# A change to a kernel

A Trainium2 kernel in Tile. Each change is traced through the code before it is run; then its result is given, and at the end why.

## The inputs

From the reference program:

~~~python
D_MODEL = 1024
BATCH = 1
SEQ = 2048
DEPTH = 1
D_MIX = D_MODEL
HEAD_DIM = 64
D_CONV = D_MIX // 4
CONV_GROUPS = D_CONV // HEAD_DIM
D_SGU = D_MIX // 4
SGU_HEADS = D_SGU // HEAD_DIM
D_SB = D_MIX - D_CONV - D_SGU
SB_HEADS = D_SB // HEAD_DIM
D_IN = 2 * D_CONV + 2 * D_SGU + 3 * D_SB
CONV_K = 31
CHUNK = 128
Q_BLOCK = 128
FFN_CONV_K = 3
D_FF = ((8 * D_MODEL // 3 + 127) // 128) * 128
EPS = 1e-6
kernel_name = "hybrid_conv_sgu_stickbreak_block"
_first_inputs = setup_inputs
_narrow_inputs = setup_inputs
~~~

The reference program's inputs, by name, type and shape:

~~~text
x: float32 [1, 2048, 1024]
g_mix: float32 [1, 1024]
w_in: float32 [1, 1024, 2560]
conv_w: float32 [1, 31, 256]
conv_b: float32 [1, 256]
conv_ln_g: float32 [1, 256]
conv_ln_b: float32 [1, 256]
sgu_ln_g: float32 [1, 256]
sgu_ln_b: float32 [1, 256]
sgu_w: float32 [1, 4, 128, 128]
sgu_b: float32 [1, 4, 128]
g_out: float32 [1, 1024]
w_out: float32 [1, 1024, 1024]
g_ffn: float32 [1, 1024]
w_up: float32 [1, 1024, 5632]
ffn_conv_w: float32 [1, 3, 5632]
ffn_conv_b: float32 [1, 5632]
w_down: float32 [1, 2816, 1024]
g_final: float32 [1024]
~~~

## The kernel

This version passes the check below. Parts that the changes do not touch are left out, as marked.

~~~python
from contextlib import ExitStack
import concourse.bass as bass
import concourse.tile as tile
from concourse import mybir
from concourse.masks import make_identity
from concourse._compat import with_exitstack
F32 = mybir.dt.float32
F32R = mybir.dt.float32r
AF = mybir.ActivationFunctionType
ALU = mybir.AluOpType
PSUM = bass.MemoryType.PSUM
DRAM = bass.MemoryType.DRAM
P = 128
EPS = 1e-6
@with_exitstack
def kernel_body(
    ctx: ExitStack,
    tc: tile.TileContext,
    x: bass.AP,
    g_mix: bass.AP,
    w_in: bass.AP,
    conv_w: bass.AP,
# ... lines 23 to 38 left out
):
    nc = tc.nc
    V, G, A, T = nc.vector, nc.gpsimd, nc.scalar, nc.tensor
    S, D = x.shape[1], x.shape[2]
    KD = D // P
    HALF = S // 2
    NTH = HALF // P
    CONV_K = conv_w.shape[1]
    HALO = CONV_K - 1
    D_FF = w_down.shape[1]
    NF = D_FF // P
    NPAIR = 4
    NKB = S // P
    NQ = S // 512
    KH = KD // 2
# ... lines 54 to 59 left out
    cpool = ctx.enter_context(tc.tile_pool(name="cpool", bufs=1))
    dpool = ctx.enter_context(tc.tile_pool(name="dpool", bufs=1, space=DRAM))
    qh_d = dpool.tile([NPAIR, P, S], F32R, tag="qh_d", name="qh_d")
    ql_d = dpool.tile([NPAIR, P, S], F32R, tag="ql_d", name="ql_d")
    kh_d = dpool.tile([NPAIR, P, S], F32R, tag="kh_d", name="kh_d")
    kl_d = dpool.tile([NPAIR, P, S], F32R, tag="kl_d", name="kl_d")
    v_d = dpool.tile([NKB, P, NPAIR * 256], F32R, tag="v_d", name="v_d")
    vr_d = dpool.tile([S + 1, NPAIR * P], F32, tag="vr_d", name="vr_d")
    yh_d = dpool.tile([8, P, S], F32R, tag="yh_d", name="yh_d")
    yl_d = dpool.tile([8, P, S], F32R, tag="yl_d", name="yl_d")
    x1_d = dpool.tile([NKB, P, D], F32, tag="x1_d", name="x1_d")
    NFH = NF // 2
    s_d = dpool.tile([2, 7, NFH, P, 512], F32, tag="s_d", name="s_d")
    wd_d = dpool.tile([4, P, NFH, 512], F32, tag="wd_d", name="wd_d")
    hc_d = dpool.tile([2, 7, 4, P, 512], F32, tag="hc_d", name="hc_d")
    def dma32(dst, src):
        nc.sync.dma_start(dst.bitcast(F32), src.bitcast(F32))
    ident = cpool.tile([P, P], F32, tag="ident", name="ident")
    mhalf = cpool.tile([P, 16], F32, tag="mhalf", name="mhalf")
    ones = cpool.tile([P, 1], F32, tag="ones", name="ones")
    vec1 = cpool.tile([P, 92], F32, tag="vec1", name="vec1")
    vec2 = cpool.tile([P, 176], F32, tag="vec2", name="vec2")
    vend = cpool.tile([P, NPAIR, NKB], F32, tag="vend", name="vend")
# ... lines 83 to 87 left out
    sgub_c = vec1[:, 88:92]
    def rstd(dst, ms, tmp):
        V.tensor_scalar(tmp, ms, EPS, None, op0=ALU.add)
        G.tensor_tensor(dst, tmp, mhalf[:, : ms.shape[-1]], op=ALU.pow)
    def mm3(ps, lh, ll, rh, rl, start, stop):
        T.matmul(ps, lh, rh, start=start, stop=False)
        T.matmul(ps, lh, rl, start=False, stop=False)
        T.matmul(ps, ll, rh, start=False, stop=stop)
    def split_pool(hi, lo, src):
        A.copy(hi, src)
        G.tensor_tensor(lo, src, hi, op=ALU.subtract)
    cl, cr = ExitStack(), ExitStack()
    def pool(stack, name, bufs, side="left", space=None):
        kw = {"space": space} if space is not None else {}
        return stack.enter_context(
            tc.tile_pool(name=name, bufs=bufs, side=side, reuse_waits="tile", **kw)
        )
    gp = pool(cl, "gp", 1)
    ep = pool(cl, "ep", 2)
    bp = pool(cl, "bp", 4)
    sp = pool(cl, "sp", 4)
    xp = pool(cl, "xp", 4)
    tp = pool(cl, "tp", 2, space=PSUM)
    cvp = pool(cl, "cvp", 1, space=PSUM)
    hp = pool(cr, "hp", 2, "right")
    wp = pool(cr, "wp", 5, "right")
    rp = pool(cr, "rp", 2, "right")
    bt = pool(cr, "bt", 1, "right", space=PSUM)
    pj = pool(cr, "pj", 3, "right", space=PSUM)
    wst_h = gp.tile([P, 4, P], F32R, tag="wst_h", name="wst_h")
    wst_l = gp.tile([P, 4, P], F32R, tag="wst_l", name="wst_l")
    glu = gp.tile([P, 2, HALO + HALF], F32, tag="glu", name="glu")
    lnc = [gp.tile([P, 256], F32, tag=f"ln{n}", name=f"ln{n}") for n in range(4)]
    clng, clnb, slng, slnb = lnc
    def constants():
        make_identity(nc, ident)
        V.memset(mhalf, -0.5)
        V.memset(ones, 1.0)
        z1 = bp.tile([1, NPAIR * P], F32, tag="b4", name="z1")
        V.memset(z1, 0.0)
        nc.sync.dma_start(vr_d[0:1], z1)
        r1 = bp.tile([92, P], F32, tag="b4", name="r1")
# ... lines 130 to 134 left out
        pt = bt.tile([P, 512], F32, tag="bt", name="pt1")
        T.transpose(pt[:, :92], r1, ident[:92, :92])
        V.tensor_copy(vec1, pt[:, :92])
    def ffn_constants():
        for h in range(2):
            r_ = bp.tile([88, P], F32, tag="b4", name="r_")
# ... lines 141 to 151 left out
            pt = bt.tile([P, 512], F32, tag="bt", name="pt2")
            T.transpose(pt[:, :88], r_, ident[:88, :88])
            V.tensor_copy(vec2[:, 88 * h : 88 * h + 88], pt[:, :88])
    def branch_constants():
        for t_, src in zip(lnc, (conv_ln_g, conv_ln_b, sgu_ln_g, sgu_ln_b)):
            nc.sync.dma_start(t_, src[0].partition_broadcast(P))
        wsr = bp.tile([P, 4, P], F32, tag="b4", name="wsr")
        nc.sync.dma_start(wsr, sgu_w[0].rearrange("h t s -> t h s"))
        wsm = bp.tile([P, 4, P], F32, tag="b4", name="wsm")
# ... lines 161 to 165 left out
        pt = bt.tile([P, 512], F32, tag="bt", name="ptw")
# ... lines 167 to 173 left out
    def load_x(hf, ch):
        hs = []
        for j in range(4):
            xi = xp.tile([P, D], F32, tag="xi", name="xi")
            nc.sync.dma_start(xi, xt[hf * NTH + ch * 4 + j])
            hs.append(xi)
        return hs
    def norm_x(hs):
        for xi in hs:
            junk = bp.tile([P, D], F32, tag="b4", name="junk")
            ms = sp.tile([P, 1], F32, tag="ms", name="ms")
            A.activation(junk, xi, AF.Square, scale=1.0 / 32.0, accum_out=ms)
            tm = sp.tile([P, 1], F32, tag="tm", name="tm")
            r = sp.tile([P, 1], F32, tag="r", name="r")
            rstd(r, ms, tm)
            V.tensor_scalar(xi, xi, r, None, op0=ALU.mult)
    def transpose_x(hs):
        hi = hp.tile([P, KD, 512], F32R, tag="hTh", name="hTh")
        lo = hp.tile([P, KD, 512], F32R, tag="hTl", name="hTl")
        for k in range(KD):
            pt = tp.tile([P, 512], F32, tag="tp", name="ptn")
            for j in range(4):
                T.transpose(
                    pt[:, j * P : (j + 1) * P], hs[j][:, k * P : (k + 1) * P], ident
                )
            A.mul(hi[:, k, :], pt, gmix_c[:, k : k + 1])
            V.scalar_tensor_tensor(
                lo[:, k, :], pt, gmix_c[:, k : k + 1], hi[:, k, :],
                op0=ALU.mult, op1=ALU.subtract,
            )
        return hi, lo
    def load_w(c0):
        his, los = [], []
        for j in range(KH):
            raw = rp.tile([P, 2, 512], F32, tag="raw", name="raw")
            nc.sync.dma_start(raw, w_in_r[:, 2 * j : 2 * j + 2, c0 : c0 + 512])
            wh = wp.tile([P, 2, 512], F32R, tag="wh", name="wh")
            wl = wp.tile([P, 2, 512], F32R, tag="wl", name="wl")
            split_pool(wh, wl, raw)
            his.append(wh)
            los.append(wl)
        return his, los
    def proj_t(w, ct, h):
        ps = pj.tile([P, 512], F32, tag="pj", name="pjt")
        cs = slice(ct * P, (ct + 1) * P)
        for k in range(KD):
            mm3(
                ps, w[0][k // 2][:, k % 2, cs], w[1][k // 2][:, k % 2, cs],
                h[0][:, k, :], h[1][:, k, :], k == 0, k == KD - 1,
            )
        return ps
    def proj_d(w, h, jj):
        ps = pj.tile([P, 512], F32, tag="pj", name="pjd")
        ts_ = slice(jj * P, (jj + 1) * P)
        for k in range(KD):
            mm3(
                ps, h[0][:, k, ts_], h[1][:, k, ts_],
                w[0][k // 2][:, k % 2, :], w[1][k // 2][:, k % 2, :],
                k == 0, k == KD - 1,
            )
        return ps
    def layernorm(dst, src, gb, bb, eng):
        mv = sp.tile([P, 4, 2], F32, tag="mv", name="mv")
        for j in range(4):
            st = sp.tile([P, 6], F32, tag="st", name="st")
            V.bn_stats(st, src[:, j, :])
            V.bn_aggr(mv[:, j, :], st)
        tm = sp.tile([P, 4], F32, tag="tm4", name="tm4")
        rs = sp.tile([P, 4], F32, tag="rs4", name="rs4")
# ... lines 243 to 254 left out
    def branch_rms(y):
        ms = sp.tile([P, 4], F32, tag="ms4", name="ms4")
        for j in range(4):
            jk = bp.tile([P, 256], F32, tag="jk", name="jk", bufs=1)
            A.activation(
                jk, y[:, j, :], AF.Square, scale=1.0 / 16.0, accum_out=ms[:, j : j + 1]
            )
        tm = sp.tile([P, 4], F32, tag="tm4", name="tm4b")
        rs = sp.tile([P, 4], F32, tag="rs4", name="rs4b")
        rstd(rs, ms, tm)
        for j in range(4):
            V.tensor_scalar(y[:, j, :], y[:, j, :], rs[:, j : j + 1], None, op0=ALU.mult)
    def store_t(src, row0, tok0):
        for t in range(2):
            pt = bt.tile([P, 512], F32, tag="bt", name="pst")
# ... lines 270 to 274 left out
            yh = ep.tile([P, 512], F32R, tag="eh", name="yh")
            yl = ep.tile([P, 512], F32R, tag="el", name="yl")
# ... lines 277 to 282 left out
    def conv_steps(cvs):
        for t in range(2):
            cv = gp.tile([P, HALF], F32, tag="cv", name="cv", bufs=2)
            cvs.append(cv)
            pc = cvp.tile([P, HALF], F32, tag="pc", name="pc")
# ... lines 288 to 299 left out
    def advance(gen, n):
        for _ in range(n):
            next(gen, None)
    def branch_a_tail(cvs, hf, q4):
        xc = bp.tile([P, 4, 256], F32, tag="b4", name="xc")
        for j2 in range(2):
            pt = bt.tile([P, 2, 256], F32, tag="bt", name="pta")
# ... lines 307 to 314 left out
        ya = bp.tile([P, 4, 256], F32, tag="b4", name="ya")
# ... lines 316 to 321 left out
    def branch_b_norm(uv):
        vn = uv[:, :, 256:512]
        layernorm(vn, vn, slng, slnb, G)
        vh = bp.tile([P, 4, 4, 64], F32R, tag="b4", name="vh")
        vl = bp.tile([P, 4, 4, 64], F32R, tag="b4", name="vl")
        vnv = vn.rearrange("p n (h d) -> p h n d", h=4)
        split_pool(vh, vl, vnv)
        return vh, vl
    def branch_b_tail(uv, vh, vl, hf, q4):
        yb = bp.tile([P, 4, 256], F32, tag="b4", name="yb")
        for h0 in (0, 2):
            pm = pj.tile([P, 2, 4, 64], F32, tag="pj", name="pm")
# ... lines 334 to 353 left out
    norm_x(xs)
    hT.append(transpose_x(xs))
    later = []
    def after(n, fn):
        later.append([n, fn])
    def tick():
        for e in list(later):
            e[0] -= 1
            if e[0] <= 0:
                later.remove(e)
                e[1]()
    def v_steps(vs, vp, n):
        G.tensor_tensor(vp, vp, vs, op=ALU.subtract)
        vt = ep.tile([P, NPAIR, 4, 64], F32R, tag="vt", name="vt", bufs=2)
        dv = vp.rearrange("p (a b d) -> p a b d", a=NPAIR, b=2)
        A.copy(vt[:, :, 0:4:3, :], dv)
        for b in range(2):
            G.tensor_tensor(
                vt[:, :, 1 + b, :], dv[:, :, b, :], vt[:, :, 3 * b, :],
                op=ALU.subtract,
            )
        dma32(v_d[n], vt.rearrange("p a b d -> p (a b d)"))
    for hf in range(2):
        for ch in range(2):
            for t in range(2):
                pg = proj_t(w, 2 + t, hT[ch])
                sg = ep.tile([P, 512], F32, tag="sg", name="sg", bufs=1)
                A.activation(sg, pg, AF.Sigmoid)
                pv = proj_t(w, t, hT[ch])
                V.tensor_tensor(
                    glu[:, t, HALO + ch * 512 : HALO + (ch + 1) * 512], pv, sg,
                    op=ALU.mult,
                )
                tick()
# ... lines 388 to 394 left out
        for q4 in range(2):
            uv = bp.tile([P, 4, 512], F32, tag="uv", name="uv", bufs=2)
            for j in range(4):
                ps = proj_d(w, hT[q4], j)
                A.activation(uv[:, j, :], ps, AF.Gelu)
                advance(conv, 2)
                tick()
            uvs.append((uv, *branch_b_norm(uv)))
        for c0, hd, ld in ((1536, kh_d, kl_d), (1024, qh_d, ql_d)):
            w = load_w(c0)
            for ct in range(NPAIR):
                for ch in range(2):
                    ps = proj_t(w, ct, hT[ch])
                    eh = ep.tile([P, 512], F32R, tag="eh", name="eh")
                    el = ep.tile([P, 512], F32R, tag="el", name="el")
                    A.copy(eh, ps)
                    V.tensor_tensor(el, ps, eh, op=ALU.subtract)
                    t0 = hf * HALF + ch * 512
                    dma32(hd[ct, :, t0 : t0 + 512], eh)
                    dma32(ld[ct, :, t0 : t0 + 512], el)
                    advance(conv, 2 if c0 == 1536 else 3)
                    tick()
                    if c0 == 1536 and ct in (0, 2) and ch == 1:
                        after(4, branch_b_tail(*uvs[ct // 2], hf, ct // 2))
        w = load_w(2048)
        nxt = []
        for j in range(NTH):
            if hf == 0 and j == 2:
                xs = load_x(1, 0)
                norm_x(xs)
            if hf == 0 and j == 4:
                nxt.append(transpose_x(xs))
                xs = load_x(1, 1)
                norm_x(xs)
            ps = proj_d(w, hT[j // 4], j % 4)
            n = hf * NTH + j
            vs = ep.tile([P, 512], F32, tag="eh", name="vs")
            vp = ep.tile([P, 512], F32, tag="el", name="vp")
            A.copy(vs, ps)
            nc.sync.dma_start(vr_d[1 + n * P : 1 + (n + 1) * P], vs)
            nc.sync.dma_start(vp, vr_d[n * P : (n + 1) * P])
# ... lines 436 to 444 left out
        if hf == 0:
            w = load_w(0)
            nxt.append(transpose_x(xs))
            hT = nxt
    def load_q(tiles, qs, pr):
        qA, qB = tiles
        t_s = slice(qs * 512, (qs + 1) * 512)
        dma32(qA[0:64], qh_d[pr, 0:64, t_s])
        dma32(qA[64:128], ql_d[pr, 0:64, t_s])
        dma32(qB[0:64], ql_d[pr, 64:128, t_s])
        dma32(qB[64:128], qh_d[pr, 64:128, t_s])
        return tiles
    def load_kv(tiles, kc, pr):
        kA, kB, lA, lB, vv = tiles
        k_s = slice(kc * 512, (kc + 1) * 512)
        for hd, th_, tl_ in ((0, kA, lA), (1, kB, lB)):
            hr = slice(64 * hd, 64 * hd + 64)
            for r in (slice(0, 64), slice(64, 128)):
                dma32(th_[r], kh_d[pr, hr, k_s])
                dma32(tl_[r], kl_d[pr, hr, k_s])
        dma32(
            vv,
            v_d[kc * 4 : kc * 4 + 4, :, pr * 256 : (pr + 1) * 256].rearrange(
                "n p c -> p n c"
            ),
        )
        return tiles
    pre = [
        xp.tile([P, D], F32R, tag="xi", name=f"pre{i}").rearrange("p (a c) -> p a c", a=2)
        for i in range(4)
    ]
    first_q = load_q((pre[0][:, 0, :], pre[0][:, 1, :]), 0, 0)
    first_kv = load_kv(
        (
            pre[1][:, 0, :], pre[1][:, 1, :], pre[2][:, 0, :], pre[2][:, 1, :],
            pre[3].rearrange("p a (n c) -> p (a n) c", c=256),
        ),
        0, 0,
    )
    while later:
        tick()
    cr.close()
    cr = ExitStack()
    kv = pool(cr, "kv", 2, "right")
    ap_ = pool(cr, "ap", 1, "right")
    tp2 = pool(cr, "tp2", 3, "right")
    co = ExitStack()
    opp = pool(co, "opp", 2, "right", space=PSUM)
    zp = pool(cr, "zp", 2, "right", space=PSUM)
    cl.close()
    cl = ExitStack()
    wo = pool(cl, "wo", 1)
    yc = pool(cl, "yc", 2)
    yb_ = pool(cl, "yb_", 2)
    xo = pool(cl, "xo", 2)
    atp = pool(cl, "atp", 2, space=PSUM)
    otp = pool(cl, "otp", 2, space=PSUM)
    mask = ap_.tile([P, 512], F32, tag="mask", name="mask")
    G.memset(mask[:, : 512 - P], 0.0)
    G.memset(mask[:, 512 - P :], 1.0)
    G.affine_select(
        out=mask[:, 512 - P :], in_=mask[:, 512 - P :], pattern=[[1, P]],
        compare_op=ALU.is_ge, fill=0.0, base=0, channel_multiplier=-1,
    )
    ch = ExitStack()
    wo0 = pool(ch, "wo0", 1)
    gffn_b = xo.tile([P, D], F32, tag="gffn_b", name="gffn_b", bufs=1)
    wo_h, wo_l = [], []
    def load_wo(f):
        raw = xo.tile([P, D], F32, tag="xo", name="rawo", bufs=3)
        nc.sync.dma_start(raw, w_out_r[f])
        pl = wo0 if f < 4 else wo
        wh = pl.tile([P, D], F32R, tag=f"woh{f}", name=f"woh{f}")
        wl = pl.tile([P, D], F32R, tag=f"wol{f}", name=f"wol{f}")
        split_pool(wh, wl, raw)
        wo_h.append(wh)
        wo_l.append(wl)
    def down_blocks():
        for f in range(NFH):
            r0 = xo.tile([P, D], F32, tag="wd0", name="wd0", bufs=1)
            r1 = xo.tile([P, D], F32, tag="wd1", name="wd1", bufs=1)
# ... lines 526 to 528 left out
            t3 = xo.tile([P, 512], F32, tag="t3", name="wd3", bufs=1)
# ... lines 530 to 536 left out
    def store_blocks(n, he, ho, eng):
# ... lines 538 to 543 left out
        t3 = xo.tile([P, 512], F32, tag="t3", name="t3", bufs=1)
# ... lines 545 to 552 left out
    def load_y(n, g, kept):
        ts_ = slice(n * P, (n + 1) * P)
        t = [yb_.tile([P, 4, P], F32R, tag=n_, name=n_, bufs=4) for n_ in ("yh", "yl")]
        nf = 4 - len(kept)
        for y, src in zip(t, (yh_d, yl_d)):
            dma32(y[:, 0:nf], src[4 * g : 4 * g + nf, :, ts_].rearrange("f p t -> p f t"))
        return t
    def load_x1(n, g):
        x1 = xo.tile([P, D], F32, tag="xo", name="x1", bufs=3)
        nc.sync.dma_start(x1, x1_d[n] if g else xt[n])
        return x1
    def out_proj(qs, g, kept=()):
# ... lines 565 to 568 left out
        for j in range(4):
            n = qs * 4 + j
            x1, (yh, yl) = nxt, ys.pop(0)
            for nh in range(2):
# ... lines 573 to 577 left out
                ps = opp.tile([P, 512], F32, tag="opp", name="pab")
                for f in range(4):
                    if f < 4 - len(kept):
                        lh, ll = yh[:, f, :], yl[:, f, :]
                    else:
                        lh, ll = (t[:, j * P : (j + 1) * P] for t in kept[f - 4])
                    wh, wl = wo_h[4 * g + f], wo_l[4 * g + f]
# ... lines 585 to 587 left out
                if g == 0:
                    V.tensor_tensor(x1[:, cs], ps, x1[:, cs], op=ALU.add)
                else:
                    V.scalar_tensor_tensor(
                        x1[:, cs], ps, rcs[qs][:, j : j + 1], x1[:, cs],
                        op0=ALU.mult, op1=ALU.add,
                    )
                if nh == 1:
                    nc.sync.dma_start(x1_d[n], x1)
                if nh == 1 and g == 1:
                    h = xo.tile([P, D], F32, tag="h", name="h")
                    ms = yb_.tile([P, 1], F32, tag="ms", name="ms2")
                    A.activation(h, x1, AF.Square, scale=1.0 / 32.0, accum_out=ms)
                    tm = yb_.tile([P, 1], F32, tag="tm", name="tm2")
                    r = yb_.tile([P, 1], F32, tag="r", name="r_ffn")
                    rstd(r, ms, tm)
                    if qs == NQ - 1:
                        V.scalar_tensor_tensor(
                            h, x1, r, gffn_b, op0=ALU.mult, op1=ALU.mult
                        )
                    else:
                        G.tensor_scalar(h, x1, r, 1.0, op0=ALU.mult, op1=ALU.mult)
                        G.tensor_tensor(h, h, gffn_b, op=ALU.mult)
                    if j % 2 == 0:
                        even = h
                    else:
                        store_blocks(n, even, h, V if qs == NQ - 1 else G)
                yield
    class Pair:
        def __init__(self, qs, pr):
            self.qs, self.pr = qs, pr
            self.carry = {}
            self.kv = {}
            if qs == 0 and pr == 0:
                self.q, self.kv[0] = first_q, first_kv
            else:
                qt = [kv.tile([P, 512], F32R, tag=n, name=n) for n in ("qA", "qB")]
                self.q = load_q(qt, qs, pr)
            self.po = None
    def front(p, kc, hd, j):
        if kc not in p.kv:
            kt = [
                kv.tile([P, 512], F32R, tag=n, name=n) for n in ("kA", "kB", "lA", "lB")
            ]
            kt.append(kv.tile([P, 4, 256], F32R, tag="vv", name="vv"))
            p.kv[kc] = load_kv(kt, kc, p.pr)
        kt, lt = p.kv[kc][hd], p.kv[kc][2 + hd]
        qt = p.q[hd]
        diag = kc == p.qs
        w_ = P * (j + 1) if diag else 512
        j_s = slice(j * P, (j + 1) * P)
        pz = zp.tile([P, 512], F32, tag="zp", name="pz")
        anchor[0] = T.matmul(
            pz[:, :w_], qt[:, j_s], kt[:, :w_], start=True, stop=False
        )
        T.matmul(pz[:, :w_], qt[:, j_s], lt[:, :w_], start=False, stop=True)
        om = ap_.tile([P, 512], F32, tag="om", name="om", bufs=13)[:, :w_]
        A.activation(om, pz[:, :w_], AF.Sigmoid, scale=-0.125)
        if diag:
            V.tensor_tensor_scan(
                om[:, ::-1], om[:, ::-1], mask[:, 512 - w_ :][:, ::-1],
                initial=1.0, op0=ALU.mult, op1=ALU.max,
            )
        else:
            V.tensor_tensor_scan(
                om[:, ::-1], om[:, ::-1], pz[:, ::-1],
                initial=p.carry[hd, j], op0=ALU.mult, op1=ALU.bypass,
            )
        p.carry[hd, j] = om[:, 0:1]
        return om
    def transpose_a(p, kc, hd, b, a4):
        j0 = b if kc == p.qs else 0
        c_ = slice(j0 * P, 512)
        pt = atp.tile([P, 512], F32, tag="atp", name="pat")
        for j in range(j0, 4):
            T.transpose(
                pt[:, j * P : (j + 1) * P], a4[j][:, b * P : (b + 1) * P], ident
            )
        ah = tp2.tile([P, 512], F32R, tag="ah", name="ah")
        al = tp2.tile([P, 512], F32R, tag="al", name="al")
        if b % 2:
            ar = tp2.tile([P, 512], F32, tag="ar", name="ar", bufs=2)
            A.copy(ar[:, c_], pt[:, c_])
            A.copy(ah[:, c_], pt[:, c_])
            G.tensor_tensor(al[:, c_], ar[:, c_], ah[:, c_], op=ALU.subtract)
        else:
            A.copy(ah[:, c_], pt[:, c_])
            V.tensor_tensor(al[:, c_], pt[:, c_], ah[:, c_], op=ALU.subtract)
        return ah, al, c_
    def times_v(p, kc, hd, b, ah, al, c_):
        if p.po is None:
            p.po = [otp.tile([P, 512], F32, tag="otp", name=f"po{h}") for h in range(2)]
        po = p.po[hd]
        vb = p.kv[kc][4][:, b, 128 * hd : 128 * hd + 128]
        first = kc == p.qs and b == 0
        T.matmul(po[:, c_], vb, ah[:, c_], start=first, stop=False)
        T.matmul(po[:, c_], vb, al[:, c_], start=False, stop=kc == 0 and b == 3)
    def finish_pair(p, sq):
        pr = p.pr
        yp = tp2.tile([P, 512], F32, tag="tmp", name="yp", bufs=2)
        tmp = tp2.tile([P, 512], F32, tag="tmp", name="tmp", bufs=2)
        for hd in range(2):
            hr = slice(64 * hd, 64 * hd + 64)
            other = slice(64 * (1 - hd), 64 * (1 - hd) + 64)
            A.copy(tmp[hr], p.po[hd][other])
            V.tensor_tensor(yp[hr], p.po[hd][hr], tmp[hr], op=ALU.add)
        y4 = yp.rearrange("p (j t) -> p j t", j=4)
        ve = vend[:, pr, 4 * p.qs : 4 * p.qs + 4]
        G.tensor_tensor(y4, y4, ve.unsqueeze(2).to_broadcast([P, 4, P]), op=ALU.add)
        if p.qs == 0:
            G.memset(yp[:, 0:1], 0.0)
        ych = yc.tile([P, 512], F32R, tag="ych", name="ych")
        ycl = yc.tile([P, 512], F32R, tag="ycl", name="ycl")
        gc = gout_c[:, 4 + pr : 5 + pr]
        A.mul(ych, yp, gc)
        V.scalar_tensor_tensor(ycl, yp, gc, ych, op0=ALU.mult, op1=ALU.subtract)
        t_s = slice(p.qs * 512, (p.qs + 1) * 512)
# ... lines 705 to 712 left out
    def load_vend():
        er = xo.tile([P, D], F32, tag="xo", name="er", bufs=3)[:NKB, 0 : NPAIR * P]
# ... lines 715 to 717 left out
        pe = opp.tile([P, 512], F32, tag="opp", name="pe")
# ... lines 719 to 726 left out
    def rms_c(sq):
        pq = opp.tile([P, 512], F32, tag="opp", name="pq")
        for j in range(4):
            T.matmul(
                pq[:, j : j + 1], sq[:, j * P : (j + 1) * P], ones, start=True, stop=True
            )
        rc = yb_.tile([P, 4], F32, tag="rc", name="rc")
        rct = yb_.tile([P, 4], F32, tag="rct", name="rct")
        V.tensor_scalar(rct, pq[:, :4], 1.0 / 512.0, EPS, op0=ALU.mult, op1=ALU.add)
        G.tensor_tensor(rc, rct, mhalf[:, :4], op=ALU.pow)
        return rc
    first_blocks = []
    def stage_first():
        ch.close()
        hs = pool(ch, "hs", 1)
        for b in range(4):
            st = []
            for j in (0, 2):
                t_ = hs.tile([P, D], F32, tag=f"hs{b}{j}", name=f"hs{b}{j}")
# ... lines 746 to 752 left out
    units = [
        (qs, pr, kc, hd)
        for qs in range(NQ)
        for pr in range(NPAIR)
        for kc in range(qs, -1, -1)
        for hd in range(2)
    ]
    pairs = {}
    anchor = [None]
    sqs, rcs = {}, {}
    debt = 0.0
    LAG_T, LAG_V = 6, 8
    WO_0, WO_S = 2, 3
    FILL_0, RATE_0, RATE = 14, 1.8, 0.65
    NU = len(units)
    a4s, parts_t = {}, {}
    rms_at = {}
    ready = [out_proj(0, 0), out_proj(1, 0)]
    last_y = []
    wd_gen = down_blocks()
    for s_ in range(4 * NU + LAG_V):
        if s_ < 4 * NU:
            u, j = divmod(s_, 4)
            qs, pr, kc, hd = units[u]
            if (qs, pr) not in pairs:
                pairs[qs, pr] = Pair(qs, pr)
            a4s.setdefault(u, []).append(front(pairs[qs, pr], kc, hd, j))
            if s_ == 0:
                nc.sync.dma_start(gffn_b, g_ffn[0].partition_broadcast(P))
            if s_ == 6:
                load_vend()
            if WO_0 <= s_ < WO_0 + 8 * WO_S and (s_ - WO_0) % WO_S == 0:
                load_wo((s_ - WO_0) // WO_S)
        if s_ >= 40 and s_ % 20 == 0:
            next(wd_gen, None)
        if s_ in rms_at:
            qs = rms_at[s_]
            rcs[qs] = rms_c(sqs[qs])
            ready.append(out_proj(qs, 1))
            if qs == 0:
                ready += [out_proj(2, 0), out_proj(3, 0)]
            elif qs == 1:
                ready.append(stage_first())
        if FILL_0 <= s_ < 4 * NU:
            debt += RATE_0 if s_ < 32 else RATE
        while debt >= 1.0:
            debt -= 1.0
            with tc.issue_after(anchor[0].ins):
                while ready and next(ready[0], ready) is ready:
                    ready.pop(0)
# ... lines 803 to 806 left out
        if 0 <= s_ - LAG_V < 4 * NU:
            u, b = divmod(s_ - LAG_V, 4)
            qs, pr, kc, hd = units[u]
            p = pairs[qs, pr]
            times_v(p, kc, hd, b, *parts_t.pop((u, b)))
            if kc == 0 and hd == 1 and b == 3:
                if pr == 0:
                    sqs[qs] = yb_.tile([P, 512], F32, tag="sq", name="sq", bufs=1)
                last_y = (last_y + [finish_pair(p, sqs[qs])])[-2:]
                if pr == NPAIR - 1:
                    rms_at[s_ + 3] = qs
    for gen in ready:
        for _ in gen:
            pass
    last = out_proj(NQ - 1, 1, last_y)
    next(last)
    rcs[NQ - 1] = rms_c(sqs[NQ - 1])
    cr.close()
    cr = ExitStack()
    wu = pool(cr, "wu", 8, "right")
    r3 = pool(cr, "r3", 2, "right")
    sm = pool(cr, "sm", 6, "right")
    s3 = pool(cr, "s3", 2, "right")
    halo = s3.tile([P, 2 * NF, 2], F32, tag="halo", name="halo", bufs=1)
    def small(dt=F32, nm="sm"):
        return sm.tile([P, 512], dt, tag="sm", name=nm)
    def raw_tile(i):
        return r3.tile([P, D], F32, tag=f"raw{i}", name=f"raw{i}")
    def v4(t):
        return t.rearrange("p (k c) -> p k c", k=4)
    def w_parts(src, nm):
        hi = wu.tile([P, KH, P], F32R, tag="wuh", name=f"wh{nm}")
        lo = wu.tile([P, KH, P], F32R, tag="wul", name=f"wl{nm}")
        split_pool(hi, lo, src)
        return hi, lo
    def up_weights(f):
        raw = []
        for s_ in range(2):
            r_ = raw_tile(s_).rearrange("p (k c) -> p k c", k=KD)
            c0 = s_ * D_FF + f * P
            nc.sync.dma_start(r_, w_up_r[:, :, c0 : c0 + P])
            raw.append(r_)
        a11, a12 = raw[0][:, 0:KH, :], raw[0][:, KH:KD, :]
        a21, a22 = raw[1][:, 0:KH, :], raw[1][:, KH:KD, :]
        s1, s2 = v4(small(nm="s1")), v4(small(nm="s2"))
        V.tensor_tensor(s1, a21, a22, op=ALU.add)
        V.tensor_tensor(s2, s1, a11, op=ALU.subtract)
        yield w_parts(a11, "11")
        yield w_parts(a12, "12")
        V.tensor_tensor(a12, a12, s2, op=ALU.subtract)
        yield w_parts(a12, "4")
        yield w_parts(s2, "2")
        V.tensor_tensor(a11, a11, a21, op=ALU.subtract)
# ... lines 860 to 862 left out
    def stage_h(hf, b, narrow):
        if narrow:
            st = [small(nm="hst") for _ in range(4)]
            for j in range(4):
                nc.sync.dma_start(st[j], hc_d[hf, b, j])
            return st
        st = []
        for j in (0, 2):
            t_ = wk.tile([P, 2 + HALF], F32, tag="wk", name="hst2")[:, :HALF]
            t_ = t_.rearrange("p (j c) -> p j c", j=2)
            nc.sync.dma_start(t_, hc_d[hf, b, j : j + 2].rearrange("j p c -> p j c"))
            st += [t_[:, 0, :], t_[:, 1, :]]
        return st
    up_parts = list(up_weights(0))
    first_blocks.append(stage_h(0, 4, True))
    for _ in last:
        pass
    ch.close()
    cl.close()
    co.close()
    cl = ExitStack()
    th = [pool(cl, "tha", 32), pool(cl, "thb", 24)]
    wk = pool(cl, "wk", 8)
    ups = pool(cl, "ups", 4, space=PSUM)
    cvp = pool(cl, "cvp", 2, space=PSUM)
    def bank(nm):
        return ups.tile([P, 512], F32, tag="ups", name=nm)
    def t_tile(i, nm):
        return th[i].tile([P, 512], F32R, tag="t", name=nm)
    def h_blocks(hf, first=()):
        staged = list(first)
        for b in range(7):
            while len(staged) < (b + 1 if hf == 1 and b < 4 else 7):
                staged.append(stage_h(hf, len(staged), len(staged) < 5))
            st = staged[b]
            parts = []
            for k in range(KH):
                pt = bank("pth")
                for j in range(4):
                    T.transpose(
                        pt[:, j * P : (j + 1) * P], st[j][:, k * P : (k + 1) * P], ident
                    )
                side = int(b >= 4) if hf == 0 else int(b < 3)
                hi, lo = t_tile(side, "thh"), t_tile(side, "thl")
                A.copy(hi, pt)
                V.tensor_tensor(lo, pt, hi, op=ALU.subtract)
                parts.append((hi, lo))
            yield parts
    def add(dst, ps, other):
        V.tensor_tensor(dst, ps, other, op=ALU.add)
        return dst
    def token_view(t, c):
        return t.rearrange("p (j c t) -> p j c t", c=2, t=P)[:, :, c, :]
    def up_quad(hf, f, parts, blocks, hook):
        us = []
        for s_ in range(2):
            u = wk.tile([P, 2 + HALF], F32, tag="wk", name=f"u{s_}")
            ft = s_ * NF + f
            if hf == 0:
                V.memset(u[:, 0:2], 0.0)
            else:
                V.tensor_copy(u[:, 0:2], halo[:, ft, :])
            us.append(u)
        ug = [token_view(us[0][:, 2:], c) for c in range(2)]
        uv = [token_view(us[1][:, 2:], c) for c in range(2)]
        def prod(i):
            ps = bank("prod")
            for k in range(KH):
                mm3(
                    ps, parts[i][0][:, k, :], parts[i][1][:, k, :],
                    blocks(i)[k][0], blocks(i)[k][1], k == 0, k == KH - 1,
                )
            hook()
            return ps
# ... lines 937 to 947 left out
        act = wk.tile([P, 2 + HALF], F32, tag="wk", name="act")[:, :HALF]
        for s_ in range(2):
# ... lines 950 to 952 left out
            cv = cvp.tile([P, HALF], F32, tag="cv", name=f"cv{s_}")
# ... lines 954 to 964 left out
    PRODUCTS = [
# ... lines 966 to 973 left out
    DIRECT = {"11": (0, 0), "21": (NFH, 0), "22": (NFH, 512)}
    COMBINED = {"1": 0, "2": 1, "3": 2, "4": 3}
    def down_weights(tb, side):
        for f0 in range(0, NFH, 2):
            n = min(2, NFH - f0)
            t_ = raw_tile(f0 // 2 % 2).rearrange("p (f c) -> p f c", f=2)[:, :n, :]
            if tb in DIRECT:
                r_, c0 = DIRECT[tb]
                src = w_down_r[r_ + f0 : r_ + f0 + n, :, c0 : c0 + 512]
                src = src.rearrange("f p c -> p f c")
            else:
                src = wd_d[COMBINED[tb], :, f0 : f0 + n, :]
            nc.sync.dma_start(t_, src)
            for i in range(n):
                hi, lo = t_tile(side, "dwh"), t_tile(side, "dwl")
                split_pool(hi, lo, t_[:, i, :])
                yield hi, lo
    def take(gen, dst, n):
        for _ in range(n):
            t_ = next(gen, None)
            if t_ is not None:
                dst.append(t_)
    def act_parts(hf, sb, m):
        parts = []
        for f0 in (0, 4, 8):
            n = min(4, NFH - f0)
            ar = v4(th[0].tile([P, 512], F32, tag="t", name="ar"))[:, :n, :]
            nc.sync.dma_start(
                ar,
                s_d[hf, sb, f0 : f0 + n, :, m * P : (m + 1) * P].rearrange(
                    "f p t -> p f t"
                ),
            )
            hi = wu.tile([P, KH, P], F32R, tag="wuh", name="sah")[:, :n, :]
            lo = wu.tile([P, KH, P], F32R, tag="wul", name="sal")[:, :n, :]
            A.copy(hi, ar)
            V.tensor_tensor(lo, ar, hi, op=ALU.subtract)
            parts += [(hi[:, i, :], lo[:, i, :]) for i in range(n)]
        return parts
    hgen = h_blocks(0, first_blocks)
    hblk = []
    for hf in range(2):
        def blocks(i):
            if i >= len(hblk):
                take(hgen, hblk, i + 1 - len(hblk))
            return hblk[i]
# ... lines 1020 to 1023 left out
        for qi, f in enumerate(order):
# ... lines 1025 to 1030 left out
                def hook():
                    take(d_gen, d_w, 2)
                    n_prod[0] += 1
                    if n_prod[0] == (3 if hf == 0 else 5):
                        first_parts.append(act_parts(hf, PRODUCTS[0][0], 0))
# ... lines 1036 to 1046 left out
            d_ = wk.tile([P, 2 + HALF], F32, tag="wk", name="d_")
# ... lines 1048 to 1056 left out
        steps = [(pi, m) for pi in range(7) for m in range(4)]
        parts = first_parts.pop()
        acc = []
        for n in range(NTH):
            a_ = wk.tile([P, 2 + HALF], F32, tag="wk", name="acc")[:, :D]
            nc.sync.dma_start(a_, x1_d[hf * NTH + n])
            acc.append(a_)
        take(d_gen, d_w, NFH)
        up_gen, up_parts = None, []
        hblk = []
        for si, (pi, m) in enumerate(steps):
            if m == 0:
# ... lines 1069 to 1071 left out
                else:
                    d_gen = None
                    gfin = [
                        th[0].tile([P, 512], F32, tag="t", name="gfin") for _ in range(2)
                    ]
                    for c_ in range(2):
                        nc.sync.dma_start(
                            gfin[c_],
                            g_final[c_ * 512 : (c_ + 1) * 512].partition_broadcast(P),
                        )
                    if hf == 0:
                        hgen = h_blocks(1)
                        up_gen = up_weights(0)
            sb, _, outs = PRODUCTS[pi]
            cur = parts
            if si + 1 < len(steps):
                parts = act_parts(hf, PRODUCTS[steps[si + 1][0]][0], steps[si + 1][1])
            if d_gen is not None:
                take(d_gen, d_w, 3)
            ps = bank("pd")
            for f in range(NFH):
                mm3(
                    ps, cur[f][0], cur[f][1], wts[f][0], wts[f][1],
                    f == 0, f == NFH - 1,
                )
            for r_, c_ in outs:
                a_ = acc[2 * m + r_][:, c_ * 512 : (c_ + 1) * 512]
                V.tensor_tensor(a_, ps, a_, op=ALU.add)
# ... lines 1100 to 1104 left out
            for r_ in range(2):
                n = 2 * m + r_
                ms = s3.tile([P, 2], F32, tag="ms", name="msf")
# ... lines 1108 to 1112 left out
                tm = s3.tile([P, 1], F32, tag="tm", name="tmf")
                r = s3.tile([P, 1], F32, tag="r", name="rf")
# ... lines 1115 to 1126 left out
_INS = [
# ... lines 1128 to 1131 left out
_OUTS = [((1, 2048, 1024), "float32")]
def kernel(**inputs):
# ... lines 1134 to 1140 left out
    for name in _INS:
        a = _np.ascontiguousarray(inputs[name])
        arrays[f"in_{name}_dram"] = a
        args.append(
            nc.dram_tensor(
# ... lines 1146 to 1148 left out
    for i, (shape, dtype) in enumerate(_OUTS):
        dt = _mybir.dt.from_np(_np.dtype(dtype))
        args.append(nc.dram_tensor(f"out_{i}_dram", shape, dt, kind="ExternalOutput").ap())
# ... lines 1152 to 1157 left out
~~~

## The check

Each version is built for the chip and then run in the instruction-level simulator with its race detector on. The run must end, and the outputs must be finite and agree with the reference within bounds. A version can fail by a data race, a semaphore race, a deadlock, NaN or inf, wrong values, a read of memory that it has not written, or a refusal by the build. The simulator fills memory that was never written with NaN and refuses most reads of bytes that still belong to an earlier tile. Tile gives a tile its slot at its first write; tiles of one tag take their slots in the order in which the code first writes them, while other ready work may be reordered; a deadlock over slots is found when the kernel is built.

## Change 1, to the kernel above

~~~diff
--- before.py
+++ after.py
@@ -1,4 +1,4 @@
-from contextlib import ExitStack
+from contextlib import ExitStack, nullcontext
 import concourse.bass as bass
 import concourse.tile as tile
 from concourse import mybir
@@ -106,12 +106,12 @@
     ep = pool(cl, "ep", 2)
     bp = pool(cl, "bp", 4)
     sp = pool(cl, "sp", 4)
-    xp = pool(cl, "xp", 4)
     tp = pool(cl, "tp", 2, space=PSUM)
     cvp = pool(cl, "cvp", 1, space=PSUM)
+    rp = pool(cr, "rp", 2, "right")
+    xp = pool(cr, "xp", 4, "right")
+    wp = pool(cr, "wp", 5, "right")
     hp = pool(cr, "hp", 2, "right")
-    wp = pool(cr, "wp", 5, "right")
-    rp = pool(cr, "rp", 2, "right")
     bt = pool(cr, "bt", 1, "right", space=PSUM)
     pj = pool(cr, "pj", 3, "right", space=PSUM)
     wst_h = gp.tile([P, 4, P], F32R, tag="wst_h", name="wst_h")
@@ -373,6 +373,29 @@
                 op=ALU.subtract,
             )
         dma32(v_d[n], vt.rearrange("p a b d -> p (a b d)"))
+    def load_q(tiles, qs, pr):
+        qA, qB = tiles
+        t_s = slice(qs * 512, (qs + 1) * 512)
+        dma32(qA[0:64], qh_d[pr, 0:64, t_s])
+        dma32(qA[64:128], ql_d[pr, 0:64, t_s])
+        dma32(qB[0:64], ql_d[pr, 64:128, t_s])
+        dma32(qB[64:128], qh_d[pr, 64:128, t_s])
+        return tiles
+    def load_kv(tiles, kc, pr):
+        kA, kB, lA, lB, vv = tiles
+        k_s = slice(kc * 512, (kc + 1) * 512)
+        for hd, th_, tl_ in ((0, kA, lA), (1, kB, lB)):
+            hr = slice(64 * hd, 64 * hd + 64)
+            for r in (slice(0, 64), slice(64, 128)):
+                dma32(th_[r], kh_d[pr, hr, k_s])
+                dma32(tl_[r], kl_d[pr, hr, k_s])
+        dma32(
+            vv,
+            v_d[kc * 4 : kc * 4 + 4, :, pr * 256 : (pr + 1) * 256].rearrange(
+                "n p c -> p n c"
+            ),
+        )
+        return tiles
     for hf in range(2):
         for ch in range(2):
             for t in range(2):
@@ -402,6 +425,20 @@
             uvs.append((uv, *branch_b_norm(uv)))
         for c0, hd, ld in ((1536, kh_d, kl_d), (1024, qh_d, ql_d)):
             w = load_w(c0)
+            if hf == 1 and c0 == 1024:
+                pre = [
+                    bp.tile([P, 4, 512], F32R, tag="uv", name=f"pre{i}", bufs=2)
+                    for i in range(2)
+                ]
+                first_q = load_q((pre[0][:, 0, :], pre[0][:, 1, :]), 0, 0)
+                first_kv = load_kv(
+                    (
+                        pre[0][:, 2, :], pre[0][:, 3, :], pre[1][:, 0, :],
+                        pre[1][:, 1, :],
+                        pre[1][:, 2:4, :].rearrange("p a (n c) -> p (a n) c", c=256),
+                    ),
+                    0, 0,
+                )
             for ct in range(NPAIR):
                 for ch in range(2):
                     ps = proj_t(w, ct, hT[ch])
@@ -446,66 +483,33 @@
             w = load_w(0)
             nxt.append(transpose_x(xs))
             hT = nxt
-    def load_q(tiles, qs, pr):
-        qA, qB = tiles
-        t_s = slice(qs * 512, (qs + 1) * 512)
-        dma32(qA[0:64], qh_d[pr, 0:64, t_s])
-        dma32(qA[64:128], ql_d[pr, 0:64, t_s])
-        dma32(qB[0:64], ql_d[pr, 64:128, t_s])
-        dma32(qB[64:128], qh_d[pr, 64:128, t_s])
-        return tiles
-    def load_kv(tiles, kc, pr):
-        kA, kB, lA, lB, vv = tiles
-        k_s = slice(kc * 512, (kc + 1) * 512)
-        for hd, th_, tl_ in ((0, kA, lA), (1, kB, lB)):
-            hr = slice(64 * hd, 64 * hd + 64)
-            for r in (slice(0, 64), slice(64, 128)):
-                dma32(th_[r], kh_d[pr, hr, k_s])
-                dma32(tl_[r], kl_d[pr, hr, k_s])
-        dma32(
-            vv,
-            v_d[kc * 4 : kc * 4 + 4, :, pr * 256 : (pr + 1) * 256].rearrange(
-                "n p c -> p n c"
-            ),
-        )
-        return tiles
-    pre = [
-        xp.tile([P, D], F32R, tag="xi", name=f"pre{i}").rearrange("p (a c) -> p a c", a=2)
-        for i in range(4)
-    ]
-    first_q = load_q((pre[0][:, 0, :], pre[0][:, 1, :]), 0, 0)
-    first_kv = load_kv(
-        (
-            pre[1][:, 0, :], pre[1][:, 1, :], pre[2][:, 0, :], pre[2][:, 1, :],
-            pre[3].rearrange("p a (n c) -> p (a n) c", c=256),
-        ),
-        0, 0,
-    )
     while later:
         tick()
     cr.close()
     cr = ExitStack()
-    kv = pool(cr, "kv", 2, "right")
+    AHEAD, AHEAD_STEPS = 250, 8
     ap_ = pool(cr, "ap", 1, "right")
     tp2 = pool(cr, "tp2", 3, "right")
+    kv = pool(cr, "kv", 2, "right")
     co = ExitStack()
+    otp = pool(co, "otp", 2, "right", space=PSUM)
     opp = pool(co, "opp", 2, "right", space=PSUM)
-    zp = pool(cr, "zp", 2, "right", space=PSUM)
     cl.close()
     cl = ExitStack()
+    zp = pool(cr, "zp", 2, space=PSUM)
+    atp = pool(cr, "atp", 2, space=PSUM)
     wo = pool(cl, "wo", 1)
     yc = pool(cl, "yc", 2)
     yb_ = pool(cl, "yb_", 2)
     xo = pool(cl, "xo", 2)
-    atp = pool(cl, "atp", 2, space=PSUM)
-    otp = pool(cl, "otp", 2, space=PSUM)
     mask = ap_.tile([P, 512], F32, tag="mask", name="mask")
-    G.memset(mask[:, : 512 - P], 0.0)
-    G.memset(mask[:, 512 - P :], 1.0)
-    G.affine_select(
-        out=mask[:, 512 - P :], in_=mask[:, 512 - P :], pattern=[[1, P]],
-        compare_op=ALU.is_ge, fill=0.0, base=0, channel_multiplier=-1,
-    )
+    with tc.high_priority(offset=AHEAD):
+        G.memset(mask[:, : 512 - P], 0.0)
+        G.memset(mask[:, 512 - P :], 1.0)
+        G.affine_select(
+            out=mask[:, 512 - P :], in_=mask[:, 512 - P :], pattern=[[1, P]],
+            compare_op=ALU.is_ge, fill=0.0, base=0, channel_multiplier=-1,
+        )
     ch = ExitStack()
     wo0 = pool(ch, "wo0", 1)
     gffn_b = xo.tile([P, D], F32, tag="gffn_b", name="gffn_b", bufs=1)
@@ -596,18 +600,33 @@
                     nc.sync.dma_start(x1_d[n], x1)
                 if nh == 1 and g == 1:
                     h = xo.tile([P, D], F32, tag="h", name="h")
-                    ms = yb_.tile([P, 1], F32, tag="ms", name="ms2")
-                    A.activation(h, x1, AF.Square, scale=1.0 / 32.0, accum_out=ms)
+                    ms = yb_.tile([P, 2], F32, tag="ms", name="ms2")
                     tm = yb_.tile([P, 1], F32, tag="tm", name="tm2")
                     r = yb_.tile([P, 1], F32, tag="r", name="r_ffn")
-                    rstd(r, ms, tm)
+                    if qs == NQ - 1:
+                        for c in range(2):
+                            jk = otp.tile([P, 512], F32, tag="otp", name="jk2")
+                            A.activation(
+                                jk, x1[:, c * 512 : (c + 1) * 512], AF.Square,
+                                scale=1.0 / 32.0, accum_out=ms[:, c : c + 1],
+                            )
+                        V.tensor_scalar(
+                            tm, ms[:, 0:1], ms[:, 1:2], EPS, op0=ALU.add, op1=ALU.add
+                        )
+                        G.tensor_tensor(r, tm, mhalf[:, :1], op=ALU.pow)
+                    else:
+                        A.activation(
+                            h, x1, AF.Square, scale=1.0 / 32.0, accum_out=ms[:, 0:1]
+                        )
+                        rstd(r, ms[:, 0:1], tm)
                     if qs == NQ - 1:
                         V.scalar_tensor_tensor(
                             h, x1, r, gffn_b, op0=ALU.mult, op1=ALU.mult
                         )
                     else:
                         G.tensor_scalar(h, x1, r, 1.0, op0=ALU.mult, op1=ALU.mult)
-                        G.tensor_tensor(h, h, gffn_b, op=ALU.mult)
+                        for c in (slice(0, 512), slice(512, D)):
+                            G.tensor_tensor(h[:, c], h[:, c], gffn_b[:, c], op=ALU.mult)
                     if j % 2 == 0:
                         even = h
                     else:
@@ -669,7 +688,8 @@
             ar = tp2.tile([P, 512], F32, tag="ar", name="ar", bufs=2)
             A.copy(ar[:, c_], pt[:, c_])
             A.copy(ah[:, c_], pt[:, c_])
-            G.tensor_tensor(al[:, c_], ar[:, c_], ah[:, c_], op=ALU.subtract)
+            with tc.high_priority(offset=150):
+                G.tensor_tensor(al[:, c_], ar[:, c_], ah[:, c_], op=ALU.subtract)
         else:
             A.copy(ah[:, c_], pt[:, c_])
             V.tensor_tensor(al[:, c_], pt[:, c_], ah[:, c_], op=ALU.subtract)
@@ -776,7 +796,11 @@
             qs, pr, kc, hd = units[u]
             if (qs, pr) not in pairs:
                 pairs[qs, pr] = Pair(qs, pr)
-            a4s.setdefault(u, []).append(front(pairs[qs, pr], kc, hd, j))
+            if s_ < AHEAD_STEPS:
+                with tc.high_priority(offset=AHEAD):
+                    a4s.setdefault(u, []).append(front(pairs[qs, pr], kc, hd, j))
+            else:
+                a4s.setdefault(u, []).append(front(pairs[qs, pr], kc, hd, j))
             if s_ == 0:
                 nc.sync.dma_start(gffn_b, g_ffn[0].partition_broadcast(P))
             if s_ == 6:
@@ -828,6 +852,7 @@
     sm = pool(cr, "sm", 6, "right")
     s3 = pool(cr, "s3", 2, "right")
     halo = s3.tile([P, 2 * NF, 2], F32, tag="halo", name="halo", bufs=1)
+    thc = pool(cr, "thc", 8, "right")
     def small(dt=F32, nm="sm"):
         return sm.tile([P, 512], dt, tag="sm", name=nm)
     def raw_tile(i):
@@ -881,32 +906,37 @@
     cl.close()
     co.close()
     cl = ExitStack()
-    th = [pool(cl, "tha", 32), pool(cl, "thb", 24)]
+    th = [pool(cl, "tha", 24), pool(cl, "thb", 24)]
     wk = pool(cl, "wk", 8)
     ups = pool(cl, "ups", 4, space=PSUM)
     cvp = pool(cl, "cvp", 2, space=PSUM)
     def bank(nm):
         return ups.tile([P, 512], F32, tag="ups", name=nm)
-    def t_tile(i, nm):
-        return th[i].tile([P, 512], F32R, tag="t", name=nm)
+    turn = [0]
+    def t_tile(i, nm, dt=F32R):
+        pl = th[i]
+        if i == 0:
+            pl = thc if turn[0] % 32 < 8 else pl
+            turn[0] += 1
+        return pl.tile([P, 512], dt, tag="t", name=nm)
+    def h_parts(hf, b, st, k):
+        pt = bank("pth")
+        for j in range(4):
+            T.transpose(pt[:, j * P : (j + 1) * P], st[j][:, k * P : (k + 1) * P], ident)
+        side = int(b >= 4) if hf == 0 else int(b < 3)
+        hi, lo = t_tile(side, "thh"), t_tile(side, "thl")
+        A.copy(hi, pt)
+        V.tensor_tensor(lo, pt, hi, op=ALU.subtract)
+        return hi, lo
     def h_blocks(hf, first=()):
         staged = list(first)
         for b in range(7):
             while len(staged) < (b + 1 if hf == 1 and b < 4 else 7):
                 staged.append(stage_h(hf, len(staged), len(staged) < 5))
-            st = staged[b]
             parts = []
-            for k in range(KH):
-                pt = bank("pth")
-                for j in range(4):
-                    T.transpose(
-                        pt[:, j * P : (j + 1) * P], st[j][:, k * P : (k + 1) * P], ident
-                    )
-                side = int(b >= 4) if hf == 0 else int(b < 3)
-                hi, lo = t_tile(side, "thh"), t_tile(side, "thl")
-                A.copy(hi, pt)
-                V.tensor_tensor(lo, pt, hi, op=ALU.subtract)
-                parts.append((hi, lo))
+            with tc.high_priority(offset=400) if hf == 0 and b == 0 else nullcontext():
+                for k in range(KH):
+                    parts.append(h_parts(hf, b, staged[b], k))
             yield parts
     def add(dst, ps, other):
         V.tensor_tensor(dst, ps, other, op=ALU.add)
@@ -997,7 +1027,7 @@
         parts = []
         for f0 in (0, 4, 8):
             n = min(4, NFH - f0)
-            ar = v4(th[0].tile([P, 512], F32, tag="t", name="ar"))[:, :n, :]
+            ar = v4(t_tile(0, "ar", F32))[:, :n, :]
             nc.sync.dma_start(
                 ar,
                 s_d[hf, sb, f0 : f0 + n, :, m * P : (m + 1) * P].rearrange(
@@ -1071,9 +1101,7 @@
                     d_gen = down_weights(PRODUCTS[pi + 1][1], (pi + 1 + hf) % 2)
                 else:
                     d_gen = None
-                    gfin = [
-                        th[0].tile([P, 512], F32, tag="t", name="gfin") for _ in range(2)
-                    ]
+                    gfin = [t_tile(0, "gfin", F32) for _ in range(2)]
                     for c_ in range(2):
                         nc.sync.dma_start(
                             gfin[c_],
~~~

### Trace

1. Hunks in order.
 - `nullcontext` is imported.
 - `xp` moves from left SBUF to right; the right order becomes `rp`, `xp`, `wp`, `hp`.
 - `load_q`/`load_kv` are defined earlier. The first q/k/v preload moves to `hf == 1 and c0 == 1024`, into two `bp` tiles of tag "uv".
 - `kv` goes after `tp2`. PSUM `otp` goes right into `co`; `zp` and `atp` go left into `cr`.
 - `mask` and the first 8 `front` calls get raised priority, and so does the odd `al` subtract.
 - `out_proj`: `ms` becomes [P,2]; for the last block the squares go to PSUM `jk2` in tag "otp". The `gffn_b` product is halved.
 - `thc` is a new right pool of 8 slots. `tha` falls from 32 to 24. `t_tile(0)` alternates by `turn[0] % 32 < 8`.
 - `h_parts` is factored out; `ar` and `gfin` now come from `t_tile(0, ...)`.

2. Does the preload read data already stored? It reads `kh_d`/`kl_d`/`qh_d`/`ql_d` of pair 0, tokens 0..511, and `v_d[0:4]`. All are produced with `hf` 0, ch 0 and j 0..3. The DRAM tiles keep their names, so Tile orders the reads after those writes. Closed.

3. Do the "uv" slots come free? Both hold the `hf` 1 `uv` tiles. `branch_b_tail(*uvs[ct // 2], ...)` is called at c0 1536, before `pre` in code order. Its body and the function it defers by four ticks are partly left out, so whether the deferred part reads `uv` is not visible. The verdict does not rest on it.

4. PSUM banks in attention: `otp` 2 + `opp` 2 on the right, `zp` 2 + `atp` 2 on the left, 8 in all. The old phase had `tp` 2 + `cvp` 2 left and `bt` 1 + `pj` 3 right. `zp`/`atp` open after `cl.close()`, and `cr.close()` pops them in LIFO order. Closed.

5. `jk2` takes an "otp" slot only at `qs == NQ - 1`, g 1, after the last `finish_pair`; `co` closes after `for _ in last`. ScalarE may write fp32 to PSUM by the Trainium skill's PSUM page. `ms[:, 0:1]` and `ms[:, 1:2]` are both written by `accum_out` before the `V.tensor_scalar` sum, and each half is scaled by 1/1024 after squaring. Closed.

6. Does `thc` fit while the attention left pools are still open?
 - In the final phase of the passing version, with `cpool` about 1952 bytes: `tha` 65536 + `thb` 49152 + `wk` 8 × 4128 = 33024 + 1952, plus right `wu` 32768 + `r3` 16384 + `sm` 12288, gives 211104. Against about 208 KiB, `s3` is at most about 1,700.
 - Attention right is `ap_` 28672 + `tp2` 20480 + `kv` 32768 = 81920, so left plus `cpool` is at most about 130,900.
 - Now about 130,900 + 61440 + 1,700 + 16384 = about 210,400, below about 212,800. Closed.

7. Does splitting one 32-slot tag into 8 + 24 still serve the live set? The old tag could give any free slot to any tile. Now tile number n goes to `thc` exactly when n mod 32 is 0..7, whatever is free in `tha`. The numbering follows the `tile()` calls in `t_tile(0)`.
 - `hf` 0 blocks, `side = int(b >= 4)`: b 0..3, four k, hi and lo = 32 tiles, n 0..31. Block 0 fills `thc`, blocks 1..3 fill `tha`. This fits exactly.

8. First down weights (W0). Their creation line is left out, but `(pi + 1 + hf) % 2` puts pi 1 on side 1 at `hf` 0, so the alternation puts pi 0 on side 0. `hook` does `take(d_gen, d_w, 2)`, four tiles per product, and only when `n_prod[0] == 3` adds `act_parts`, three `ar`. On that reading W0 gets n 32..43, `ar` gets 44..46, and the other 10 W0 get 47..56. The next number is 57. W0 numbers 32..39 occupy all eight `thc` slots once block 0 has been read.

9. pi 0, with those 22 weights live: `mm3(ps, cur[f][0], cur[f][1], wts[f][0], wts[f][1], ...)` reads every `wts[f]` in each of m 0..3. Next weights go to side 1, so only `ar` draws numbers, three per step for the following step:
 - m 0: 57..59, `tha`, for m 1.
 - m 1: 60..62, `tha`, for m 2.
 - m 2: 63, 64, 65, for m 3. 64 % 32 = 0 and 65 % 32 = 1, so these two need `thc`.
 `thc` holds eight W0 tiles, each still to be read by m 3's matmuls. The m 3 matmuls of f 4..10 need the parts copied from `ar` 64 and 65. The DMA into `ar` 64 needs a slot that only m 3's matmuls release. This is a cycle. The old 32-slot tag had 10 slots beside the 22 weights.

10. Could reordering break the cycle? Reordering ready work does not help: the `ar` write lacks a slot, the copy lacks its data, the m 3 matmul lacks its operand, and the weight's release lacks that matmul. The edges are data and slot dependences, not queue order. `tha` has free slots (14 W0 of 24), but `pl` was chosen at the call.

11. Does the finding hang only on the hidden start in step 8? A second place on the same count: pi 0 ends at 69. Odd pi adds 12 `ar` + 22 weights = 34, even pi 12: 103, 115, 149, 161, then pi 5 covers 161..194. Its order is three `ar`, six weights, repeated: `ar` 161..163, W 164..169, `ar` 170..172, W 173..178, `ar` 179..181, W 182..187, `ar` 188..190, W 191..194.
 - `thc` numbers are 160..167 and 192..199, so W 164..167 and 192..194 make seven live weights there. `gfin` takes 195 and 196, both `thc`. Nine are wanted for eight slots.
 - `ar` 197..199, needed for pi 6 m 1, come after `gfin[1]` in the same tag. No weight leaves before m 3. That is another cycle.

12. Middle trip as contrast: pi 3 (115..148) puts only W 128..132 in `thc`, five weights, so `ar` still passes. The `hf` 1 blocks are 32 consecutive numbers, hence exactly 8 + 24. Those fit; the seven long-lived weights and two `gfin` of step 11 do not.

13. Rest: raised priorities only reorder ready work, and the first 8 `front` calls are all diagonal with initial 1.0. The halved `gffn_b` product covers 0..511 and 512..D. Nothing found.

14. Weighing: steps 9 and 11 show slot cycles in `thc`, the first at pi 0 m 3 of the down projection, independent of schedule. The unseen lines could shift the numbering, which leaves some doubt. A deadlock over slots is found when the kernel is built, before any simulation, so the forecast is a deadlock at build.

Verdict before the run: it deadlocks (chance of passing: 8 in 100).

### Result

The version deadlocked.

~~~text
DeadlockException: Deadlock detected!
Tile hst2_18281 (needed by I-18282, InstDMACopy from kernel.py::898) is waiting for a slot of tag 'wk' of pool 'wk' (bufs=8); all of that tag's slots are held by acc_16154, acc_16156, acc_16158, acc_16160, acc_16162, acc_16164, acc_16166, acc_16168.
Tile gfin_17807 (needed by I-17809, InstDMACopy from kernel.py::1106) is waiting for a slot of tag 't' of pool 'thc' (bufs=8); all of that tag's slots are held by dwh_17550, dwh_17554, dwh_17765, dwl_17551, dwl_17555, dwl_17760, dwl_17766, gfin_17806.
Tile raw0_18612 (needed by I-18613, InstDMACopy from kernel.py::872) is waiting for a slot of tag 'raw0' (without tag= or offset=, a tile's tag is its name) of pool 'r3' (bufs=2); all of that tag's slots are held by raw0_17907, raw0_18384.
Tile raw1_18614 (needed by I-18615, InstDMACopy from kernel.py::872) is waiting for a slot of tag 'raw1' (without tag= or offset=, a tile's tag is its name) of pool 'r3' (bufs=2); all of that tag's slots are held by raw1_17909, raw1_18386.
Tile jkf_18045 (needed by I-18046, InstActivation from kernel.py::1137) is waiting for a slot of tag 'sm' of pool 'sm' (bufs=6); all of that tag's slots are held by hst_17996, hst_17997, hst_17998, hst_17999, s1_17911, s2_17912.
If the tiles on a line above must be live at the same time, raise bufs= for their tag or give some of them another tag.
  line 1180, in kernel: with _tile.TileContext(nc, schedule_with_timeline_sim=True) as tc:
~~~

## Trying a fix

Step 11 found this: `gfin_17807` waits for `thc` (bufs=8), held by seven live `dwh`/`dwl` weights and `gfin_17806`. A repair must stop `turn` mixing weights with `ar` and `gfin`: the 22 weights fit `tha`'s 24, leaving `thc` for the others.

~~~diff
--- before.py
+++ after.py
@@ -907,5 +907,5 @@
     co.close()
     cl = ExitStack()
-    th = [pool(cl, "tha", 24), pool(cl, "thb", 24)]
+    th = [pool(cl, "tha", 24), pool(cl, "thb", 24), thc]
     wk = pool(cl, "wk", 8)
     ups = pool(cl, "ups", 4, space=PSUM)
@@ -913,11 +913,6 @@
     def bank(nm):
         return ups.tile([P, 512], F32, tag="ups", name=nm)
-    turn = [0]
     def t_tile(i, nm, dt=F32R):
-        pl = th[i]
-        if i == 0:
-            pl = thc if turn[0] % 32 < 8 else pl
-            turn[0] += 1
-        return pl.tile([P, 512], dt, tag="t", name=nm)
+        return th[i].tile([P, 512], dt, tag="t", name=nm)
     def h_parts(hf, b, st, k):
         pt = bank("pth")
@@ -925,4 +920,6 @@
             T.transpose(pt[:, j * P : (j + 1) * P], st[j][:, k * P : (k + 1) * P], ident)
         side = int(b >= 4) if hf == 0 else int(b < 3)
+        if b == 3 * hf:
+            side = 2
         hi, lo = t_tile(side, "thh"), t_tile(side, "thl")
         A.copy(hi, pt)
@@ -1028,5 +1025,5 @@
         for f0 in (0, 4, 8):
             n = min(4, NFH - f0)
-            ar = v4(t_tile(0, "ar", F32))[:, :n, :]
+            ar = v4(t_tile(2, "ar", F32))[:, :n, :]
             nc.sync.dma_start(
                 ar,
@@ -1102,5 +1099,5 @@
                 else:
                     d_gen = None
-                    gfin = [t_tile(0, "gfin", F32) for _ in range(2)]
+                    gfin = [t_tile(2, "gfin", F32) for _ in range(2)]
                     for c_ in range(2):
                         nc.sync.dma_start(
~~~

`thc` now serves eight tiles of one block per half, then short-lived `ar` tiles and two `gfin`; weights use 22 of `tha`'s 24 slots, and the other three blocks exactly 24. Space is unchanged. The risk is block 3 of the second half, which must wait for both `gfin` tiles: it is likely taken in the last step, after its matmuls, where PSUM banks suffice. Unprinted lines could still hide another cycle. Chance of passing: 82 in 100.

The patched version passed the check.

The run confirms that the build finds no cycle and that the outputs agree, not on a chip. It did not test the two `thc` uses apart, nor show where block 3 is taken, which the forecast guessed from left-out lines. The patch cures the fault and keeps the early eight-slot pool. It gives up sharing: `ar` and `gfin` cannot use `tha`'s spare slots, and one block per half is bound to `thc`. The try's "A repair must stop `turn` mixing" is too strong: the message itself also offers a larger `bufs` or another tag for some of the tiles, which no run here tried.

## Why change 1 failed

The rule, from the message and the setup, is that a tile needs a free slot of its own tag and pool; room in another pool does not help. Before the change one 32-slot tag protected these lines: 22 weights, 2 `gfin` and two sets of three `ar` make 30, and any free slot could serve any of them.

On a chip. The build stops while the instructions are being ordered, so no program exists and nothing reaches a chip.

The trace in hindsight. Step 11 decided it: its count for products 5 and 6 gives the message's holders and waiter.

Step 9 is false, as is step 14 where it ranks that place first: "This is a cycle" at product 0. Step 10 falls with it, where it says that nothing breaks that cycle. The weights of the last product and the first `gfin` were traced long after product 0 and got slots, so product 0 was not stuck. The order in step 8, with W0 on all of 32..39, rests on left-out lines. Its total survives, since the numbers at products 5 and 6 match.

The deferred `uv` reads that step 3 left open are no fault: the patched version keeps the same preload into tag "uv" and passes.

To carry over. When one slot tag is split into two pools chosen by a call counter, run the count to the last trip and compare, per pool, the long-lived tiles plus the next tile needed to release them with that pool's `bufs`.
